# A change to a kernel

A Trainium2 kernel in raw Bass. Each change is traced through the code before it is run; then its result is given, and at the end why.

## The inputs

From the reference program:

~~~python
D_MODEL = 1024
BATCH = 1
SEQ = 256
DEPTH = 2
ROPE_THETA = 10000.0
MLA_HEADS = 8
MLA_NOPE_DIM = 64
MLA_ROPE_DIM = 32
MLA_V_DIM = 64
MLA_Q_RANK = 768
MLA_KV_RANK = 256
Q_BLOCK = 128
NSA_HEADS = 8
NSA_GROUPS = 2
NSA_HEADS_PER_GROUP = NSA_HEADS // NSA_GROUPS
NSA_HEAD_DIM = 64
CMP_BLOCK = 32
CMP_STRIDE = 16
CMP_HIDDEN = 2 * NSA_HEAD_DIM
SEL_BLOCK = 64
SEL_TOPN = 16
WINDOW = 512
NSA_Q_CHUNK = 64
FORCE_SCORE = 1e9
PEER_HEADS = 8
PEER_KEY_DIM = 128
PEER_N_KEYS = 128
PEER_N_EXPERTS = PEER_N_KEYS * PEER_N_KEYS
PEER_TOPK = 16
PEER_TOKEN_CHUNK = 128
DEEPNORM_ALPHA = (2 * DEPTH) ** 0.25
DEEPNORM_BETA = (8 * DEPTH) ** -0.25
LN_EPS = 1e-5
RMS_EPS = 1e-6
NEG_BIG = -1e30
MLA_MIX = MLA_HEADS * MLA_V_DIM
NSA_MIX = NSA_HEADS * NSA_HEAD_DIM
IN_WIDTHS = (MLA_Q_RANK, MLA_KV_RANK, MLA_ROPE_DIM, NSA_MIX,
             6 * NSA_GROUPS * NSA_HEAD_DIM, 3 * NSA_HEADS, 2 * D_MODEL)
IN_WIDTH = sum(IN_WIDTHS)
kernel_name = "hybrid_mla_nsa_peer_deepnorm"
~~~

The reference program's inputs, by name, type and shape:

~~~text
x: float32 [1, 256, 1024]
positions: int32 [1, 256]
ln_in_g: float32 [1024]
ln_in_b: float32 [1024]
w_in: float32 [2, 1024, 4408]
mla_q_norm: float32 [2, 768]
mla_w_uq: float32 [2, 768, 768]
mla_kv_norm: float32 [2, 256]
mla_w_ukv: float32 [2, 256, 1024]
nsa_cmp_k_pe: float32 [2, 32, 64]
nsa_cmp_k_w1: float32 [2, 2048, 128]
nsa_cmp_k_w2: float32 [2, 128, 64]
nsa_cmp_v_pe: float32 [2, 32, 64]
nsa_cmp_v_w1: float32 [2, 2048, 128]
nsa_cmp_v_w2: float32 [2, 128, 64]
w_branch_mla: float32 [2, 512, 1024]
w_branch_nsa: float32 [2, 512, 1024]
w_out: float32 [2, 1024, 1024]
ln1_g: float32 [2, 1024]
ln1_b: float32 [2, 1024]
peer_w_query: float32 [2, 1024, 1024]
peer_sub_keys: float32 [2, 8, 2, 128, 64]
peer_u: float32 [2, 16384, 1024]
peer_v: float32 [2, 16384, 1024]
ln2_g: float32 [2, 1024]
ln2_b: float32 [2, 1024]
~~~

## The kernel

This version passes the check below. Parts that the changes do not touch are left out, as marked.

~~~python
from contextlib import ExitStack
import numpy as np
import concourse.bass as bass
from concourse import mybir
F32 = mybir.dt.float32
F32R = mybir.dt.float32r
I32 = mybir.dt.int32
U32 = mybir.dt.uint32
BF16 = mybir.dt.bfloat16
ALU = mybir.AluOpType
ACT = mybir.ActivationFunctionType
AX = mybir.AxisListType
P = 128
SEQ, D, DEPTH = 256, 1024, 2
TT = SEQ // P
DK = D // P
# ... lines 17 to 24 left out
NKEYS, TOPK = 128, 16
# ... lines 26 to 44 left out
SLOTS = 4
N_LAT, N_UQ, N_UKV, N_B, N_A, N_MG, N_BR, N_OUT, N_PQ = 8, 6, 2, 4, 8, 16, 8, 8, 8
MG_EARLY = 2
T_LAT = 0
T_UQ = T_LAT + N_LAT
# ... lines 50 to 54 left out
T_BR = T_MG2 + N_MG - MG_EARLY
MG_TILE = [T_MG + c for c in range(MG_EARLY)] + [T_MG2 + c for c in range(N_MG - MG_EARLY)]
T_OUT = T_BR + N_BR
T_PQ = T_OUT + N_OUT
FRONT = T_PQ + N_PQ
T_U = FRONT
T_V = T_U + NKEYS
NT = T_V + NKEYS
TURNS = NT // SLOTS
AHEAD = 3
assert NT % SLOTS == 0 and FRONT % SLOTS == 0
# ... lines 66 to 79 left out
W_UQ, W_UKV, W_A, W_OUT, W_V = range(5)
NWIDE = 5
R_LAT, R_LN1, R_LN2 = TT, TT + 1, 2 * TT + 1
OPEN = 1
# ... lines 84 to 87 left out
    tt, i = divmod(u, len(UNITS))
    kind, hg = UNITS[i]
    tr = [X_AT + u] if tt == 0 else [X_AT + 6 + 2 * (u - 6), X_AT + 7 + 2 * (u - 6)]
    return kind, hg, tt, tt * 4 + O_OF[i], tr
def place_of(u, h):
# ... lines 93 to 98 stand in the diff
        self.apart = apart
    def link(self, ins):
        ins.then_inc(self.sem, 1)
        self.n += 1
        self.eng.wait_ge(self.sem, self.base + self.n)
        if self.apart is not None:
            self.eng.sem_inc(self.apart, 1)
# ... lines 106 to 108 left out
    def settle(self):
        self.eng.wait_ge(self.sem, self.base + self.n)
        if self.apart is not None:
            self.eng.sem_inc(self.apart, 1)
    def end(self):
        assert self.n == self.per_pass, (self.n, self.per_pass)
def build(nc, t, out):
    with ExitStack() as ctx:
        def sem(name):
            return ctx.enter_context(nc.semaphore(name))
        base = 16512
        def at(name, shape, dt, offset):
            return nc.alloc_sbuf_tensor_at(name, shape, dt, offset=base + offset)
        K = 1024
        big = at("big", [P, NKEYS // JB, SEQ // TB, JB, TB], F32, 0)
# ... lines 124 to 127 left out
        pqT = at("pqT", [P, HEADS, SEQ], F32, 0)
        q_tok = at("q_tok", [P, TT, HEADS, QKD], F32, 16 * K)
        k_tok = at("k_tok", [P, TT, HEADS, QKD], F32, 22 * K)
        v_mla = at("v_mla", [P, TT, HEADS, VDIM], F32, 28 * K)
        keys = at("keys", [P, HEADS, NKEYS], F32, 24 * K)
# ... lines 133 to 138 stand in the diff
        v_win = at("v_win", [P, TT, GW], F32, 55 * K)
        v_sel = at("v_sel", [P, TT, GW], F32, 56 * K)
        cmp_tok = at("cmp_tok", [P, TT, 2, GROUPS, 2, HD], F32, 57 * K)
        rope_a = at("rope_a", [P, ROT * HD], F32, 61 * K)
        rope_b = at("rope_b", [P, ROT * HD], F32, 61 * K + 3584)
# ... lines 144 to 155 left out
        scr = at("scr", [P, 16, 2 * NKEYS], F32, 112 * K)
        o = 128 * K
        xs = at("xs", [P, TT, D], F32, o)
        xT_hi = at("xT_hi", [P, DK, SEQ], F32R, o + 8 * K)
        xT_lo = at("xT_lo", [P, DK, SEQ], F32R, o + 16 * K)
        hot_i = at("hot_i", [P, HOTS, 4, P], F32, o + 8 * K)
        hot_j = at("hot_j", [P, HOTS, 4, P], F32, o + 16 * K)
        w_hi = at("w_hi", [P, SLOTS, SEQ], F32R, o + 16 * K)
        w_lo = at("w_lo", [P, SLOTS, SEQ], F32R, o + 20 * K)
        raw = at("raw", [P, SLOTS, 1024], F32, o + 24 * K)
        lo = at("lo", [P, SLOTS, 1024], F32R, o + 24 * K)
        hi = at("hi", [P, SLOTS, 1024], F32R, o + 40 * K)
# ... lines 168 to 194 left out
        r_s = small("r_s", [P, 2, NKEYS])
        r_s2 = small("r_s2", [P, 2, NKEYS])
# ... lines 197 to 225 left out
        pos_f = small("pos_f", [P, TT])
        freq = small("freq", [P, 48])
        ang = at("ang", [P, 4, TT, 48], F32, 112 * K)
        warm = small("warm", [P, 2])
        acc = ctx.enter_context(nc.psum_tensor("acc", [P, 2, 512], F32))
# ... lines 231 to 236 stand in the diff
        acc_ready = sem("acc_ready")
        acc_read = [sem("acc_read0"), sem("acc_read1")]
        tr_ready = sem("tr_ready")
        tr_read = [sem("tr_read0"), sem("tr_read1")]
        wide_ready = sem("wide_ready")
# ... lines 242 to 289 left out
        w_hi_done = sem("w_hi_done")
        w_lo_done = sem("w_lo_done")
# ... lines 292 to 300 left out
        def _(sp):
            for free in slot_free:
                sp.sem_inc(free, OPEN)
            sp.dma_start(pos_i[:], t["positions"]).then_inc(pos_loaded, 16)
            sp.dma_start(freq[:], t["freq"].partition_broadcast(P)).then_inc(pos_loaded, 16)
            for tt in range(TT):
                sp.dma_start(xs[:, tt], t["x"][:, tt]).then_inc(x_loaded[tt], 16)
            def load(l, src, first, turns, skip=0):
                with sp.Fori(0, turns) as q:
                    for s in range(SLOTS):
# ... lines 311 to 325 stand in the diff
            for c in range(2):
                sp.wait_ge(x_ready, last + 2 + c + 1)
                sp.dma_start(out[:, 1, 512 * c:512 * c + 512], xs[:, 1, 512 * c:512 * c + 512]).then_inc(stored, 16)
            sp.wait_ge(stored, 48)
        @block.gpsimd
        def _(pool):
# ... lines 332 to 355 left out
            for l in range(DEPTH):
                pool.wait_ge(slot_free[SLOTS - 1], OPEN + l * TURNS)
# ... lines 358 to 360 left out
                for first, chunks in ((0, range(1, 6)), (6, range(7, 8))):
                    for c in chunks:
                        pool.wait_ge(sq_done, l * N_LAT + c + 1)
                        nc.gpsimd.tensor_tensor(sq[:, first], sq[:, first], sq[:, c], ALU.add).then_inc(sq_sum, 1)
                        pool.wait_ge(sq_sum, l * 6 + (c if first == 0 else 6))
                rsqrt(5 * l + R_LAT, 0, 2 * TT)
                pool.wait_ge(slot_free[(T_MG - 1) % SLOTS], OPEN + l * TURNS + (T_MG - 1) // SLOTS + 1)
# ... lines 368 to 373 left out
                for tt in range(TT):
                    rsqrt(5 * l + R_LN1 + tt, tt, tt + 1)
                pool.wait_ge(tr_read[X_PK % 2], OPEN + l * (NTR // 2) + NTR // 2)
                pool.wait_ge(slot_free[(T_V - 1) % SLOTS], OPEN + l * TURNS + (T_V - 1) // SLOTS + 1)
                pool.sem_inc(apart, 1)
                with pool.Fori(0, NG // HOTS) as i:
                    for e in range(HOTS):
                        pool.wait_ge(acc_ready, l * NREADY + (R_G + 1 - HOTS) + (i * HOTS + e))
                        toks = picksT[:, 0, bass.ds(i * (4 * HOTS) + 4 * e, 4)].unsqueeze(2).broadcast_to([P, 4, P])
                        nc.gpsimd.tensor_tensor(hot_i[:, e], iota[:].unsqueeze(1).broadcast_to([P, 4, P]), toks,
                                                ALU.subtract).then_inc(differences_ready, 1)
                pool.wait_ge(w_lo_done, l * NKEYS + 48)
                for r in range(2):
                    pool.dma_start(ln_par[:, r], t["ln"][l * 2 + 2, r].partition_broadcast(P)).then_inc(ln_loaded, 16)
                for tt in range(TT):
                    rsqrt(5 * l + R_LN2 + tt, tt, tt + 1)
        @block.scalar
        def _(act):
# ... lines 392 to 399 stand in the diff
                act.wait_ge(tr_ready, l * NTR + i + 1)
                nc.scalar.activation(dst, src, ACT.Identity).then_inc(tr_read[i % 2], 1)
            def warm_up(func, n):
                nc.scalar.activation(warm[:, 1:2], warm[:, 0:1], func).then_inc(warm_step, 1)
                act.wait_ge(warm_step, n)
            act.wait_ge(consts_ready, 1)
            nc.scalar.activation(ident_r[:], ident[:], ACT.Identity).then_inc(masks_ready, 1)
            nc.scalar.activation(causal_r[:], causal[:], ACT.Identity).then_inc(masks_ready, 1)
            for l in range(DEPTH):
                warm_up(ACT.Gelu, l * 2 + 1)
                def transposed_hi(first, tt, dst):
                    for cg in range(2):
                        if tt == 0:
                            act.wait_ge(tr_ready, l * NTR + first + cg + 1)
                            src = tr[:, cg]
                        else:
                            act.wait_ge(wide_x_ready, l * 4 + (2 if first == X_XT2 else 0) + cg + 1)
                            src = wide[:, 0, 512 * cg:512 * cg + 512]
                        nc.scalar.activation(dst(2 * tt + cg), src.rearrange("p (c t) -> p c t", c=4),
                                             ACT.Identity).then_inc(tr_hi, 1)
                def xT_part(g):
                    tt, cg = divmod(g, 2)
                    return xT_hi[:, 4 * cg:4 * cg + 4, tt * P:(tt + 1) * P]
                split_hi(l, 0, 0)
                transposed_hi(X_XT, 0, xT_part)
                for n in range(1, AHEAD):
                    split_hi(l, 0, n)
# ... lines 427 to 431 left out
                for c in range(N_LAT):
                    tile_used(l, (T_LAT + c) // SLOTS, (T_LAT + c) % SLOTS)
# ... lines 434 to 436 left out
                    nc.scalar.activation(cq_hi[:, c], acc[:, c % 2, :SEQ], ACT.Identity,
                                         scale=lat_g[:, c:c + 1]).then_inc(lat_hi, 1)
                    tile_step(l, T_LAT + c)
                for n in range(T_UQ, T_UKV):
                    tile_step(l, n)
                n = T_UKV - 1
                tile_used(l, n // SLOTS, n % SLOTS)
                for tt in range(TT):
                    nc.scalar.activation(ngate[:, tt], acc[:, tt, 2 * GW + ROPE:WB], ACT.Sigmoid).then_inc(ngate_ready, 1)
                for n in range(T_UKV, T_MG):
                    tile_step(l, n)
                def gate_copy(c, split=True):
                    n, use = MG_TILE[c], MG_USE[c]
                    tile_used(l, n // SLOTS, n % SLOTS)
                    nc.scalar.activation(gates[:, c], acc[:, use % 2, :SEQ], ACT.Identity).then_inc(acc_read[use % 2], 1)
                    if split:
                        tile_step(l, n)
                for c in range(MG_EARLY):
                    gate_copy(c)
                for n in range(T_A, T_MG2):
                    tile_step(l, n)
                for c in range(MG_EARLY, 4):
                    gate_copy(c)
                def heads_copy(i, part, width, bank, scale=1.0):
                    act.wait_ge(tr_ready, l * NTR + i + 1)
                    nc.scalar.activation(part, tr[:width, bank].rearrange("p (h t) -> p h t", h=4), ACT.Identity,
                                         scale=scale).then_inc(tr_read[bank], 1)
                for first, dst in ((X_Q, qT), (X_K, kT)):
# ... lines 465 to 475 left out
                nc.scalar.activation(hid_n[:nb, 1], wide[:nb, 1, :P], ACT.Gelu).then_inc(hid_ready, 1)
# ... lines 477 to 487 left out
                def copy_o(oi):
# ... lines 489 to 491 left out
                    nc.scalar.activation(oT_hi[:, i // 2, 2 * (i % 2):2 * (i % 2) + 2, tt * P:(tt + 1) * P],
                                         acc[:, bank, :256].rearrange("p (c t) -> p c t", c=2), ACT.Identity).then_inc(o_hi, 1)
# ... lines 494 to 536 left out
                for q in range(4):
                    tile_step(l, T_BR + 4 + q)
                    act.wait_ge(mix_sum, l * 4 + q + 1)
                    nc.scalar.activation(xT_hi[:, 2 * q:2 * q + 2], mix[:, q % 2, 0].rearrange("p (f t) -> p f t", f=2),
                                         ACT.Identity).then_inc(mix_hi, 1)
# ... lines 542 to 544 left out
                tile_step(l, T_PQ - 1)
                transposed_hi(X_XT2, 1, xT_part)
                warm_up(ACT.Gelu, l * 2 + 2)
                with act.Fori(0, N_PQ // SLOTS) as i:
                    for e in range(SLOTS):
                        tile_used(l, (i + (T_PQ + e) // SLOTS), (T_PQ + e) % SLOTS)
                        nc.scalar.activation(pqT[:, i * SLOTS + e], acc[:, e % 2, :SEQ],
                                             ACT.Identity).then_inc(acc_read[e % 2], 1)
                        split_hi(l, (i + (T_PQ + e + AHEAD) // SLOTS), (T_PQ + e + AHEAD) % SLOTS)
                for c in range(4):
                    act.wait_ge(acc_ready, l * NREADY + R_SCR + 2 * c + 1)
                    ins = nc.scalar.activation(scr[:, 4 * c:4 * c + 4, 0:P],
                                               score_bank(acc, wide, c, 0).rearrange("p (u n) -> p u n", u=4), ACT.Identity)
# ... lines 558 to 561 left out
                def gelu_tile(i, e):
                    n = T_U + e
                    tile_used(l, (i * 2 + n // SLOTS), n % SLOTS)
                    nc.scalar.activation(big[:, i * 2 + e // JB, :, e % JB], acc[:, e % 2, :SEQ].rearrange("p (g t) -> p g t", t=TB),
                                         ACT.Gelu).then_inc(acc_read[e % 2], 1)
                def after_gelu(i, e):
                    n = T_U + e + AHEAD
                    split_hi(l, (i * 2 + n // SLOTS), n % SLOTS)
# ... lines 570 to 574 left out
                with act.Fori(1, NKEYS // 8 - 1) as i:
# ... lines 576 to 578 left out
                for e in range(8):
                    gelu_tile(NKEYS // 8 - 1, e)
# ... lines 581 to 583 left out
                    if e < 7:
                        after_gelu(NKEYS // 8 - 1, e)
# ... lines 586 to 593 left out
                with act.Fori(0, NG // HOTS - 1) as i:
# ... lines 595 to 604 left out
                after_gelu(NKEYS // 8 - 1, 7)
                def split_w_hi(i, c, s):
                    nc.scalar.activation(w_hi[:, s].rearrange("p (g t) -> p g t", t=TB), big[:, i + c // JB, :, c % JB],
                                         ACT.Identity).then_inc(w_hi_done, 1)
                for b in range(2):
# ... lines 610 to 629 stand in the diff
                dve.wait_ge(tr_ready, l * NTR + i + 1)
                nc.vector.tensor_copy(dst, src).then_inc(tr_read[i % 2], 1)
            def statistics(tt, chain):
                for c in range(2):
                    chain.link(nc.vector.bn_stats(stats[:, tt, c], xs[:, tt, 512 * c:512 * c + 512]))
                dve.sem_inc(apart, 1)
                chain.link(nc.vector.bn_aggr(mv[:, tt], stats[:, tt].rearrange("p c s -> p (c s)")))
            def normalise(tt, nth, loads, chain, meanwhile=None):
                nc.vector.tensor_scalar(var[:, tt:tt + 1], mv[:, tt, 1:2], LN_EPS, None, ALU.add).then_inc(var_ready, 1)
                dve.wait_ge(ln_loaded, loads)
                chain.link(nc.vector.scalar_tensor_tensor(out=xs[:, tt], in0=xs[:, tt], scalar=mv[:, tt, 0:1],
                                                          in1=ln_par[:, 0], op0=ALU.subtract, op1=ALU.mult))
                if meanwhile is not None:
                    meanwhile()
                dve.wait_ge(rstd_ready, nth + 1)
# ... lines 645 to 648 left out
            dve.sem_inc(mixed_ready, OPEN)
# ... lines 650 to 658 left out
            nc.vector.tensor_tensor(next_b[:, G16:], ident[:, G16:], ident[:, :P - G16], ALU.subtract).then_inc(whole_ready, 1)
            nc.vector.tensor_scalar(minus_iota[:], iota[:], -1.0, None, ALU.mult).then_inc(whole_ready, 1)
            nc.vector.tensor_scalar(ones_b[:], iota[:], 0.0, 1.0, ALU.mult, ALU.add).then_inc(whole_ready, 1)
            for l in range(DEPTH):
                st = Steps(dve, dve_step, l * DVE_STEPS, DVE_STEPS)
                def transposed_lo(layer, nth, g):
                    tt, cg = divmod(g, 2)
                    dve.wait_ge(tr_hi, layer * 8 + nth * 4 + g + 1)
                    src = tr[:, cg] if tt == 0 else wide[:, 0, 512 * cg:512 * cg + 512]
                    part = (slice(None), slice(4 * cg, 4 * cg + 4), slice(tt * P, (tt + 1) * P))
                    nc.vector.tensor_tensor(xT_lo[part], src.rearrange("p (c t) -> p c t", c=4), xT_hi[part].bitcast(F32),
                                            ALU.subtract).then_inc(tr_read[cg] if tt == 0 else wide_x_read, 1)
                def rotate(dst, src, cos, sin, heads, width, tmp_a, tmp_b, release=None):
                    h = width // 2
                    a = tmp_a[:, :heads * width].rearrange("p (h d) -> p h d", d=width)
                    b = tmp_b[:, :heads * width].rearrange("p (h d) -> p h d", d=width)
                    full = [P, heads, width]
                    half = [P, heads, h]
                    st.link(nc.vector.tensor_tensor(a, src, cos.unsqueeze(1).broadcast_to(full), ALU.mult))
                    st.link(nc.vector.tensor_tensor(b[:, :, :h], src[:, :, h:], sin[:, :h].unsqueeze(1).broadcast_to(half), ALU.mult))
                    st.link(nc.vector.tensor_tensor(b[:, :, h:], src[:, :, :h], sin[:, h:].unsqueeze(1).broadcast_to(half), ALU.mult))
                    if release is not None:
# ... lines 681 to 685 left out
                split_lo(l, 0, 0)
                transposed_lo(l, 0, 2)
                transposed_lo(l, 0, 3)
                split_lo(l, 0, 1)
                split_lo(l, 0, 2)
# ... lines 691 to 708 left out
                for c in range(N_LAT):
                    dve.wait_ge(lat_hi, l * N_LAT + c + 1)
                    nc.vector.scalar_tensor_tensor(out=cq_lo[:, c], in0=acc[:, c % 2, :SEQ], scalar=lat_g[:, c:c + 1],
                                                   in1=cq_hi[:, c].bitcast(F32), op0=ALU.mult,
                                                   op1=ALU.subtract).then_inc(acc_read[c % 2], 1)
# ... lines 714 to 778 left out
                for tt in range(TT):
                    def release():
                        nc.vector.tensor_copy(v_win[:, tt], wide[:, tt, ROT * HD:]).then_inc(wide_read[tt], 1)
# ... lines 782 to 795 left out
                for c in range(2):
                    for par in range(2):
                        rows = slice(par * HD, par * HD + HD)
                        for g in range(GROUPS):
                            src = bass.AP(cmpT[rows, 2 * c + g].tensor, cmpT[rows, 2 * c + g].offset + par,
# ... lines 801 to 812 left out
                tile_step(l, MG_TILE[5])
# ... lines 814 to 824 left out
                for tt in range(TT):
                    e = cs[:, tt, :, :NCMP]
                    st.link(nc.vector.tensor_reduce(cst[:, tt, 0], e, AX.X, ALU.max))
                    nc.vector.tensor_tensor(e, e, cst[:, tt, 0].unsqueeze(2).broadcast_to(m3),
                                            ALU.subtract).then_inc(cmp_shifted, 1)
                tile_step(l, MG_TILE[6])
# ... lines 831 to 840 left out
                tile_step(l, MG_TILE[7])
# ... lines 842 to 844 left out
                def largest(u):
                    keys_n = (unit(u)[2] + 1) * P
                    dve.wait_ge(wide_ready, l * NU + u + 1)
                    nc.vector.tensor_reduce(negmax[:, u % 2], wide[:, u % 2].rearrange("p (h k) -> p h k", h=4)[:, :, :keys_n],
# ... lines 849 to 860 left out
                def copy_pT(u):
                    for kb, i in enumerate(unit(u)[4]):
                        if i % 2 == 1:
                            tr_copy(l, i, pT[:, u % 2, kb], tr[:, 1])
                def output_lo(oi):
# ... lines 866 to 869 left out
                    nc.vector.tensor_tensor(oT_lo[part], acc[:, bank, :256].rearrange("p (c t) -> p c t", c=2),
                                            oT_hi[part].bitcast(F32), ALU.subtract).then_inc(acc_read[bank], 1)
                def branch_out(c, dst):
                    n, b = T_BR + c, BR_USE[c] % 2
                    e, q = divmod(c, 4)
                    tile_used(l, n // SLOTS, n % SLOTS)
# ... lines 876 to 882 stand in the diff
                    if u + 1 < NU:
                        largest(u + 1)
                    if u + 8 < N_MG:
                        weights_out(u + 1)
                    copy_pT(u)
                    if u + 8 < N_MG:
                        tile_step(l, MG_TILE[u + 8])
# ... lines 890 to 897 left out
                def mixed_lo(q):
                    dve.wait_ge(mix_hi, l * 4 + q + 1)
                    nc.vector.tensor_tensor(xT_lo[:, 2 * q:2 * q + 2], mix[:, q % 2, 0].rearrange("p (f t) -> p f t", f=2),
                                            xT_hi[:, 2 * q:2 * q + 2].bitcast(F32), ALU.subtract).then_inc(mixed_ready, 1)
                for q in range(4):
# ... lines 903 to 916 stand in the diff
                        if tt == 0:
                            dve.wait_ge(half_ready, l * 2 + nth + 1)
                        else:
                            tile_used(l, last_tile // SLOTS, last_tile % SLOTS)
                        nc.vector.scalar_tensor_tensor(out=xs[:, tt], in0=xs[:, tt], scalar=ALPHA, in1=wide[:, tt],
                                                       op0=ALU.mult, op1=ALU.add).then_inc(wide_read[tt], 1)
# ... lines 923 to 929 stand in the diff
                transposed_lo(l, 1, 3)
                for n in range(T_PQ - AHEAD + 1, T_PQ):
                    tile_step(l, n)
                with dve.Fori(0, N_PQ // SLOTS) as i:
                    for e in range(SLOTS):
                        split_lo(l, (i + (T_PQ + e + AHEAD) // SLOTS), (T_PQ + e + AHEAD) % SLOTS)
                for c in range(4):
                    dve.wait_ge(acc_ready, l * NREADY + R_SCR + 2 * c + 2)
                    ins = nc.vector.tensor_copy(scr[:, 4 * c:4 * c + 4, P:],
                                                score_bank(acc, wide, c, 1).rearrange("p (u n) -> p u n", u=4))
# ... lines 940 to 946 left out
                dve.sem_inc(apart, 1)
                def route(i, turn, splits):
# ... lines 949 to 953 left out
                    stages = [
# ... lines 955 to 967 left out
                        [lambda: nc.vector.max_index(r_pos[:, 8:16], r_best[:, 8:16], r_c2[:]),
                         lambda: nc.vector.tensor_scalar(unit_gates, r_best[:], r_best[:, 0:1], None, ALU.subtract)],
# ... lines 970 to 981 left out
                    for g, stage in enumerate(stages):
# ... lines 983 to 989 left out
                def after_route(i, e):
                    n = T_U + e + AHEAD
                    split_lo(l, (i * 2 + n // SLOTS), n % SLOTS)
                after_route(0, 0)
                route(0, 0, (1, 2))
                with dve.Fori(0, NKEYS // 8 - 1) as i:
# ... lines 996 to 1004 left out
                after_route(NKEYS // 8 - 1, 3)
                tr_copy(l, X_PK, picksT[:, 0:2], tr[:, X_PK % 2].rearrange("p (k t) -> p k t", k=2))
                after_route(NKEYS // 8 - 1, 4)
                tr_copy(l, X_PK + 1, picksT[:, 2], tr[:, (X_PK + 1) % 2, :SEQ])
                for e in range(5, 7):
                    after_route(NKEYS // 8 - 1, e)
                tile_used(l, (T_V - 1) // SLOTS, (T_V - 1) % SLOTS)
                for b in range(2):
                    dve.wait_ge(tr_read[b], OPEN + l * (NTR // 2) + NTR // 2)
                dve.sem_inc(apart, 1)
                def gated_rows(i, e):
                    dve.wait_ge(apart_j_ready, l * NG + (i * HOTS + (e + 1)))
                    nc.vector.scalar_tensor_tensor(
                        out=hot_j[:, e % HOTS], in0=wide[:, e % HOTS // 2, 512 * (e % 2):512 * (e % 2) + 512].rearrange("p (t j) -> p t j", t=4),
# ... lines 1019 to 1027 left out
                with dve.Fori(0, NG // HOTS - 1) as i:
# ... lines 1029 to 1035 left out
                def split_w_lo(i, c, s):
                    dve.wait_ge(w_hi_done, l * NKEYS + (i * SLOTS + (c + 1)))
                    part = w_hi[:, s].bitcast(F32).rearrange("p (g t) -> p g t", t=TB)
                    nc.vector.tensor_tensor(w_lo[:, s].rearrange("p (g t) -> p g t", t=TB), big[:, i + c // JB, :, c % JB], part,
                                            ALU.subtract).then_inc(w_lo_done, 1)
                for b in range(2):
                    dve.wait_ge(acc_read[b], OPEN + l * (NACC // 2) + NACC // 2)
                for j in range(AHEAD):
# ... lines 1044 to 1062 stand in the diff
                pe_.wait_ge(acc_read[use % 2], OPEN + l * (NACC // 2) + use // 2)
            def tr_free(l, use):
                pe_.wait_ge(tr_read[use % 2], OPEN + l * (NTR // 2) + use // 2)
            def wide_free(l, use):
                for tt in range(TT):
                    pe_.wait_ge(wide_read[tt], OPEN + l * NWIDE + use)
            def columns_tile(s, xh, xl, bank):
                for k in range(DK):
                    c = slice(k * P, (k + 1) * P)
                    dst = acc[:, bank, :SEQ]
                    mm(dst, lo[:, s, c], xh[:, k], start=k == 0, stop=False)
# ... lines 1074 to 1085 stand in the diff
                elif last:
                    ins.then_inc(half_ready, 1)
            for free in (*acc_read, *tr_read, *wide_read):
                pe_.sem_inc(free, OPEN)
            pe_.wait_ge(consts_ready, 1)
            pe_.wait_ge(masks_ready, 2)
            for l in range(DEPTH):
                def transpose_x(first, nth, use):
                    for g in range(4):
                        tt, cg = divmod(g, 2)
                        pe_.wait_ge(x_ready, 4 * nth + g + 1)
                        if tt == 0:
                            tr_free(l, first + cg)
                            dst, done = tr[:, cg], tr_ready
                        else:
                            if cg == 0:
                                pe_.wait_ge(wide_read[0], OPEN + l * NWIDE + use)
                            dst, done = wide[:, 0, 512 * cg:512 * cg + 512], wide_x_ready
# ... lines 1104 to 1107 left out
                def xT_written(first, nth):
                    for b in range(2):
                        pe_.wait_ge(tr_read[b], OPEN + l * (NTR // 2) + first // 2 + 1)
                    pe_.wait_ge(wide_x_read, 2 * nth + 2)
                transpose_x(X_XT, 2 * l, W_UQ)
                xT_written(X_XT, 2 * l)
                for c in range(N_LAT):
                    n = T_LAT + c
                    acc_free(l, A_LAT + c)
                    tile_ready(l, n // SLOTS, n % SLOTS)
                    columns_tile(n % SLOTS, xT_hi, xT_lo, c % 2)
                def square_sums():
                    pe_.wait_ge(sq_sum, l * 6 + 6)
                    for b in range(2):
                        acc_free(l, A_RMS + b)
                        for tt in range(TT):
                            ins = mm(acc[:, b, tt:tt + 1], sq[:, 6 * b, tt * P:(tt + 1) * P], ones[:, 0:1], start=True, stop=True)
# ... lines 1125 to 1128 left out
                for c in range(N_UQ):
                    n = T_UQ + c
                    latent_ready(c)
                    tile_ready(l, n // SLOTS, n % SLOTS)
                    rows_tile(n % SLOTS, cq_hi[:, c], cq_lo[:, c], c == 0, c == N_UQ - 1, 384, (0, 384))
# ... lines 1134 to 1137 left out
                for q in range(N_B):
                    n = T_B + q
                    tile_ready(l, n // SLOTS, n % SLOTS)
                    s = n % SLOTS
                    for kk in range(2):
                        k = 2 * q + kk
                        c = slice(kk * WB, (kk + 1) * WB)
                        for tt in range(TT):
                            tok = slice(tt * P, (tt + 1) * P)
                            dst = acc[:, tt, :WB]
                            mm(dst, xT_lo[:, k, tok], hi[:, s, c], start=k == 0, stop=False)
                            mm(dst, xT_hi[:, k, tok], lo[:, s, c], start=False, stop=False)
                            ins = mm(dst, xT_hi[:, k, tok], hi[:, s, c], start=False, stop=k == DK - 1)
                    ins.then_inc(slot_free[s], 1)
# ... lines 1152 to 1169 left out
                def transpose_heads(use, sources, rows):
                    tr_free(l, use)
                    pe_.sem_inc(apart, 1)
# ... lines 1173 to 1194 left out
                pe_.wait_ge(wide_read[1], OPEN + l * NWIDE + W_OUT)
# ... lines 1196 to 1200 left out
                def transpose_hid(c):
                    tr_free(l, X_HT + c)
                    pe_.sem_inc(apart, 1)
# ... lines 1204 to 1236 left out
                def scores(u):
                    kind, hg, tt, oi, trs = unit(u)
                    keys_n = (tt + 1) * P
                    if u < 2:
                        pe_.wait_ge(wide_read[u], OPEN + l * NWIDE + W_OUT)
                    else:
                        pe_.wait_ge(exp_ready, l * NU + u - 1)
                    tok = slice(tt * P, (tt + 1) * P)
# ... lines 1245 to 1269 left out
                def outputs(u):
                    kind, hg, tt, oi, trs = unit(u)
                    bank = O_USE[oi] % 2
                    first = kind != "win"
# ... lines 1274 to 1280 left out
                    if kind == "sel":
# ... lines 1282 to 1284 left out
                        for dst, p in zip(both, pairs(pcT[:NCMP, 4 * hg:4 * hg + 4, tt * P:(tt + 1) * P])):
                            mm(dst, vc[:NCMP, hg], p, start=True, stop=False, skip_group_check=True)
                        first = False
                    for kb, use in enumerate(trs):
                        pe_.wait_ge(tr_read[use % 2], OPEN + l * (NTR // 2) + use // 2 + 1)
                    for kb in range(tt + 1):
                        last = kind != "sel" and kb == tt
                        pt = pT[:, u % 2, kb].rearrange("p (h t) -> p h t", h=4)
                        if kind == "mla":
                            for h in range(4):
                                ins = mm(out(h), v_mla[:, kb, 4 * hg + h], pt[:, h], start=kb == 0 and h < 2, stop=last,
                                         skip_group_check=True)
                        else:
                            v = (v_sel if kind == "sel" else v_win)[:, kb, hg * HD:(hg + 1) * HD]
                            for dst, p in zip(both, pairs(pt)):
                                ins = mm(dst, v, p, start=False, stop=last, skip_group_check=True)
                    if kind != "sel":
                        ins.then_inc(acc_ready, 1)
                def branch_tile(c):
                    n, bank = T_BR + c, BR_USE[c] % 2
                    s = n % SLOTS
                    acc_free(l, BR_USE[c])
                    tile_ready(l, n // SLOTS, s)
                    for f in range(2):
                        for k in range(4):
                            w = slice(k * 256 + f * P, k * 256 + f * P + P)
                            dst = acc[:, bank, f * SEQ:(f + 1) * SEQ]
                            mm(dst, lo[:, s, w], oT_hi[:, c // 4, k], start=k == 0, stop=False)
                            mm(dst, hi[:, s, w], oT_lo[:, c // 4, k], start=False, stop=False)
                            ins = mm(dst, hi[:, s, w], oT_hi[:, c // 4, k], start=False, stop=k == 3)
                    ins.then_inc(slot_free[s], 1)
# ... lines 1316 to 1336 left out
                    branch_tile(c)
                wide_free(l, W_OUT)
                for k in range(N_OUT - SLOTS):
                    n = T_OUT + k
                    pe_.wait_ge(mixed_ready, OPEN + l * 4 + k // 2 + 1)
# ... lines 1342 to 1352 stand in the diff
                with pe_.Fori(0, N_PQ // SLOTS) as i:
                    for e in range(SLOTS):
                        s, q = (T_PQ + e) % SLOTS, (T_PQ + e) // SLOTS
                        pe_.wait_ge(acc_read[e % 2], OPEN + l * (NACC // 2) + (i * 2 + (A_PQ + e) // 2))
                        tile_ready(l, (i + q), s)
                        columns_tile(s, xT_hi, xT_lo, e % 2)
# ... lines 1359 to 1361 left out
                for c in range(4):
# ... lines 1363 to 1365 left out
                    elif c == 1:
                        wide_free(l, W_V)
                    for r in range(4):
                        for p in range(2):
                            rows = slice(p * HD, (p + 1) * HD)
                            tt, h = divmod(4 * c + r, HEADS)
                            ins = mm(score_bank(acc, wide, c, p)[:, r * P:(r + 1) * P], pqT[rows, h, tt * P:(tt + 1) * P], keys[rows, h],
# ... lines 1373 to 1375 left out
                def u_tile(i, e):
                    s, q = (T_U + e) % SLOTS, (T_U + e) // SLOTS
                    pe_.wait_ge(acc_read[e % 2], OPEN + l * (NACC // 2) + (i * 4 + (A_U + e) // 2))
                    tile_ready(l, (i * 2 + q), s)
                    columns_tile(s, xT_hi, xT_lo, e % 2)
                def apart_j(tt, i, e, fresh):
                    dst = wide[:, e // 2, 512 * (e % 2):512 * (e % 2) + 512].rearrange("p (t j) -> p t j", t=4)
                    ins = mm(dst, places_b[:, tt], next_b[:, bass.ds(i * (4 * HOTS) + 4 * e, 4)].unsqueeze(2).broadcast_to([P, 4, P]),
                             start=fresh, stop=not fresh, skip_group_check=True)
                    if fresh:
                        ins = mm(dst, ones_b[0:1], minus_iota[0:1].unsqueeze(1).broadcast_to([1, 4, P]),
                                 start=False, stop=True, skip_group_check=True)
                    ins.then_inc(apart_j_ready, 1)
                with pe_.Fori(0, NKEYS // 8 - 1) as i:
                    for e in range(8):
                        u_tile(i, e)
                for e in range(8):
                    u_tile(NKEYS // 8 - 1, e)
# ... lines 1394 to 1399 left out
                    if e == 6:
                        pe_.wait_ge(whole_ready, 4 + l + 1)
                        wide_free(l, W_V)
                        for q in range(HOTS):
                            apart_j(0, 0, q, True)
                def gates_of(i, e):
# ... lines 1406 to 1408 left out
                    for r in range(4):
                        ins = mm(acc[:, e % 2, r * P:(r + 1) * P], hot_i[:, e, r], hot_j[:, e, r], start=True, stop=True)
                    ins.then_inc(acc_ready, 1)
                def step(i, nxt, fresh=False):
                    for e in range(HOTS):
                        gates_of(i, e)
                        if nxt is not None:
                            apart_j(*nxt, e, fresh)
                half = NG // HOTS // TT
                with pe_.Fori(0, half - 1) as i:
                    step(i, (0, i + 1))
                step(half - 1, (1, 0), True)
                with pe_.Fori(half, 2 * half - 1) as i:
                    step(i, (1, i - (half - 1)))
                step(2 * half - 1, None)
                pe_.sem_inc(apart, 1)
                def v_tile(i, e, first, last, tts=range(TT)):
                    s, q = (T_V + e) % SLOTS, (T_V + e) // SLOTS
                    pe_.wait_ge(w_lo_done, l * NKEYS + (i * SLOTS + (e + 1)))
                    tile_ready(l, (i + q), s)
                    rows_tile(s, w_hi[:, s], w_lo[:, s], first, last, 512, (0, 512), tts)
                for e in range(SLOTS):
                    v_tile(0, e, e == 0, False)
                with pe_.Fori(1, NKEYS // SLOTS - 1) as i:
# ... lines 1433 to 1440 stand in the diff
    L = DEPTH
    w_in = a["w_in"]
    def columns(w, first, width=P):
        part = w[:, first:first + width]
        return part.reshape(-1, P, width).transpose(1, 0, 2).reshape(P, -1)
    front = np.zeros((L, FRONT, P, 1024), np.float32)
    for l in range(L):
# ... lines 1448 to 1450 left out
        for c in range(N_LAT):
            front[l, T_LAT + c] = columns(w, c * P)
        for c in range(N_UQ):
            front[l, T_UQ + c, :, :HEADS * QKD] = a["mla_w_uq"][l, c * P:(c + 1) * P]
        for c in range(N_UKV):
            front[l, T_UKV + c] = a["mla_w_ukv"][l, c * P:(c + 1) * P]
        for q in range(N_B):
            front[l, T_B + q, :, :2 * WB] = columns(wb[q * 2 * P:(q + 1) * 2 * P], 0, WB)
        for k in range(N_A):
            front[l, T_A + k] = wa[k * P:(k + 1) * P]
        for c in range(N_MG):
            front[l, MG_TILE[c]] = columns(w, C_MG + c * P)
        for q in range(4):
            front[l, T_BR + 2 * q] = columns(a["w_branch_mla"][l], q * 256, 256)
            front[l, T_BR + 2 * q + 1] = columns(a["w_branch_nsa"][l], q * 256, 256)
        for k in range(N_OUT):
            front[l, T_OUT + k] = a["w_out"][l, k * P:(k + 1) * P]
        for h in range(N_PQ):
            front[l, T_PQ + h] = columns(a["peer_w_query"][l], h * P)
    def odd_even(x, width):
        return x.reshape(L, 16, 2, HD, width).transpose(0, 2, 3, 1, 4).reshape(L, P, 16, width)
    got = {
# ... lines 1473 to 1477 left out
        "front": front,
# ... lines 1479 to 1482 left out
        "sub_keys": a["peer_sub_keys"].transpose(0, 2, 4, 1, 3).reshape(L, P, HEADS, NKEYS),
        "peer_u": a["peer_u"].reshape(L, P, NKEYS, DK, P).transpose(0, 2, 4, 3, 1).reshape(L, NKEYS, P, 1024),
        "peer_v": a["peer_v"].reshape(L, P, NKEYS, D).transpose(0, 2, 1, 3),
# ... lines 1486 to 1499 left out
~~~

## The check

Each version is built for the chip and then run in the instruction-level simulator with its race detector on. The run must end, and the outputs must be finite and agree with the reference within bounds. A version can fail by a data race, a semaphore race, a deadlock, NaN or inf, wrong values, a read of memory that it has not written, or a refusal by the build. The simulator fills memory that was never written with NaN and refuses most reads of bytes that still belong to an earlier tile. The race detector takes semaphore waits and drains, with what follows from them, as order. Queue order serves between TensorE's matmuls and transposes, except in the row-tile case below; on another engine it does not order a compute instruction's write after an earlier compute instruction's read, whatever the distance. It also counts as data races, when nothing orders them, two engines on one PSUM bank and 32-partition quadrant, reads included; two matmuls from different row tiles of one tiling mode into one bank and quadrant; and two Pool instructions in which different Q7 cores both read or both write the same 16 partitions, the cores being counted from each operand's start partition. A wait on an engine's compute instruction covers its earlier compute instructions. Most reads of SBUF or PSUM bytes last written under another tensor's name are refused, padding included.

## Change 1, to the kernel above

~~~diff
--- before.py
+++ after.py
@@ -93,6 +93,10 @@
     return h if unit(u)[0] == "mla" else 2 * (h % 2) + h // 2
 def score_bank(acc, wide, c, p):
     return acc[:, p] if c % 2 == 0 else wide[:, c // 2, 512 * p:512 * p + 512]
+OWN = (T_PQ - 1, NT - 1)
+def nth_split(n):
+    first = n // SLOTS * SLOTS
+    return first + (0, 2, 3, 1)[n - first] if first + SLOTS - 1 in OWN else n
 class Steps:
     def __init__(self, eng, sem, base, per_pass, apart=None):
         self.eng, self.sem, self.base, self.per_pass, self.n = eng, sem, base, per_pass, 0
@@ -133,6 +137,9 @@
         qT = at("qT", [P, HEADS, SEQ], F32, 32 * K)
         kT = at("kT", [P, HEADS, SEQ], F32, 40 * K)
         ln_par = at("ln_par", [P, 2, D], F32, 40 * K)
+        own_raw = at("own_raw", [P, 1024], F32, 32 * K)
+        own_lo = at("own_lo", [P, 1024], F32R, 32 * K)
+        own_hi = at("own_hi", [P, 1024], F32R, 36 * K)
         rot = at("rot", [P, TT, ROT, HD], F32, 48 * K)
         y_mla = at("y_mla", [P, 4, 512], F32, 16 * K)
         mix = at("mix", [P, 2, 2, 512], F32, 48 * K)
@@ -231,6 +238,7 @@
         tr = ctx.enter_context(nc.psum_tensor("tr", [P, 2, 512], F32))
         wide = ctx.enter_context(nc.psum_tensor("wide", [P, TT, 1024], F32))
         loaded = [sem(f"loaded{s}") for s in range(SLOTS)]
+        own_loaded = sem("own_loaded")
         hi_done = sem("hi_done")
         lo_done = sem("lo_done")
         slot_free = [sem(f"slot_free{s}") for s in range(SLOTS)]
@@ -311,15 +319,39 @@
                         turn = l * TURNS + (q + first // SLOTS)
                         sp.wait_ge(slot_free[s], OPEN + turn)
                         sp.dma_start(raw[:, s], src[l, q * SLOTS + (skip + s)]).then_inc(loaded[s], 16)
+            def load_tile(l, n, src):
+                s = n % SLOTS
+                sp.wait_ge(slot_free[s], OPEN + l * TURNS + n // SLOTS)
+                sp.dma_start(raw[:, s], src).then_inc(loaded[s], 16)
+            def load_past_own(l, first):
+                for n in range(first, first + SLOTS):
+                    if n == first + SLOTS - 1:
+                        sp.wait_ge(slot_free[SLOTS - 1], OPEN + l * TURNS + n // SLOTS)
+                        sp.sem_inc(loaded[SLOTS - 1], 16)
+                    load_tile(l, n, t["front"][l, n])
             for l in range(DEPTH):
-                load(l, t["front"], 0, T_BR // SLOTS)
+                if l == 0:
+                    load(l, t["front"], 0, T_BR // SLOTS)
+                else:
+                    load_past_own(l, T_LAT)
+                    load(l, t["front"], SLOTS, T_BR // SLOTS - 1, SLOTS)
                 for c in range(N_BR):
                     n = T_BR + c
                     sp.wait_ge(slot_free[n % SLOTS], OPEN + l * TURNS + n // SLOTS)
                     sp.dma_start(raw[:, n % SLOTS], t["front"][l, T_BR + 2 * (c % 4) + c // 4]).then_inc(loaded[n % SLOTS], 16)
-                load(l, t["front"], T_OUT, (FRONT - T_OUT) // SLOTS, T_OUT)
+                for n in range(T_OUT, T_OUT + SLOTS):
+                    load_tile(l, n, t["front"][l, n])
+                sp.dma_start(own_raw[:], t["front"][l, T_PQ - 1]).then_inc(own_loaded, 16)
+                for n in range(T_OUT + SLOTS, T_PQ - 1):
+                    load_tile(l, n, t["front"][l, n])
+                load_past_own(l, T_PQ)
+                load(l, t["front"], T_PQ + SLOTS, 1, T_PQ + SLOTS)
                 load(l, t["peer_u"], T_U, NKEYS // SLOTS)
-                load(l, t["peer_v"], T_V, NKEYS // SLOTS)
+                load(l, t["peer_v"], T_V, NKEYS // SLOTS - 1)
+                sp.wait_ge(w_lo_done, l * NKEYS + 48)
+                sp.dma_start(own_raw[:], t["peer_v"][l, NKEYS - 1]).then_inc(own_loaded, 16)
+                for n in range(NT - SLOTS, NT - 1):
+                    load_tile(l, n, t["peer_v"][l, n - T_V])
             last = 2 * TT * (2 * DEPTH)
             sp.wait_ge(x_ready, last + 2)
             sp.dma_start(out[:, 0], xs[:, 0]).then_inc(stored, 16)
@@ -392,8 +424,14 @@
             def split_hi(l, q, s):
                 act.wait_ge(loaded[s], (l * TURNS + q + 1) * 16)
                 nc.scalar.activation(hi[:, s], raw[:, s], ACT.Identity).then_inc(hi_done, 1)
+            def split_own_hi(l, nth):
+                act.wait_ge(own_loaded, (l * 2 + nth + 1) * 16)
+                nc.scalar.activation(own_hi[:], own_raw[:], ACT.Identity).then_inc(hi_done, 1)
             def tile_step(l, n):
-                split_hi(l, (n + AHEAD) // SLOTS, (n + AHEAD) % SLOTS)
+                if n + AHEAD != T_PQ - 1:
+                    split_hi(l, (n + AHEAD) // SLOTS, (n + AHEAD) % SLOTS)
+                if n + AHEAD == T_PQ - SLOTS:
+                    split_own_hi(l, 0)
             def tile_used(l, q, s):
                 act.wait_ge(slot_free[s], OPEN + l * TURNS + q + 1)
             def tr_copy(l, i, dst, src):
@@ -610,20 +648,35 @@
                     act.wait_ge(acc_read[b], OPEN + l * (NACC // 2) + NACC // 2)
                 for j in range(AHEAD):
                     split_w_hi(0, j, j)
-                with act.Fori(0, NKEYS // SLOTS - 1) as i:
+                def split_both_hi(i, e):
+                    n = T_V + e + AHEAD
+                    split_hi(l, (i + n // SLOTS), n % SLOTS)
+                    split_w_hi(i, e + AHEAD, n % SLOTS)
+                with act.Fori(0, NKEYS // SLOTS - 2) as i:
                     for e in range(SLOTS):
-                        n = T_V + e + AHEAD
-                        split_hi(l, (i + n // SLOTS), n % SLOTS)
-                        split_w_hi(i, e + AHEAD, n % SLOTS)
-                split_hi(l, TURNS - 1, SLOTS - 1)
+                        split_both_hi(i, e)
+                for e in range(SLOTS):
+                    split_both_hi(NKEYS // SLOTS - 2, e)
+                    if e == 1:
+                        split_own_hi(l, 1)
                 split_w_hi(0, NKEYS - 1, SLOTS - 1)
         @block.vector
         def _(dve):
             def split_lo(l, q, s):
                 dve.wait_ge(hi_done, l * NT + q * SLOTS + s + 1)
                 nc.vector.tensor_tensor(lo[:, s], raw[:, s], hi[:, s].bitcast(F32), ALU.subtract).then_inc(lo_done, 1)
+            def split_lo_of(l, n):
+                s = n % SLOTS
+                dve.wait_ge(hi_done, l * NT + nth_split(n) + 1)
+                if n in OWN:
+                    nc.vector.tensor_tensor(own_lo[:], own_raw[:], own_hi[:].bitcast(F32), ALU.subtract).then_inc(lo_done, 1)
+                else:
+                    nc.vector.tensor_tensor(lo[:, s], raw[:, s], hi[:, s].bitcast(F32), ALU.subtract).then_inc(lo_done, 1)
             def tile_step(l, n):
-                split_lo(l, (n + AHEAD) // SLOTS, (n + AHEAD) % SLOTS)
+                if n + AHEAD != T_PQ - 1:
+                    split_lo_of(l, n + AHEAD)
+                if n + AHEAD == T_PQ - SLOTS:
+                    split_lo_of(l, T_PQ - 1)
             def tile_used(l, q, s):
                 dve.wait_ge(slot_free[s], OPEN + l * TURNS + q + 1)
             def tr_copy(l, i, dst, src):
@@ -876,7 +929,8 @@
                     dve.wait_ge(gates_ready, l * 4 + q + 1)
                     nc.vector.tensor_tensor(dst.rearrange("p (f t) -> p f t", f=2), acc[:, b].rearrange("p (f t) -> p f t", f=2),
                                             gates[:, 8 * e + 2 * q:8 * e + 2 * q + 2], ALU.mult).then_inc(acc_read[b], 1)
-                    tile_step(l, n)
+                    if e == 0:
+                        tile_step(l, n)
                 largest(0)
                 weights_out(0)
                 for u in range(NU):
@@ -903,14 +957,12 @@
                     if q >= 2:
                         dve.wait_ge(mixed_ready, OPEN + l * 4 + q - 1)
                     branch_out(4 + q, mix[:, q % 2, 1])
-                    if q > 0:
-                        mixed_lo(q - 1)
                     for use in (BR_USE[q], BR_USE[4 + q]):
                         dve.wait_ge(acc_read[use % 2], OPEN + l * (NACC // 2) + use // 2 + 1)
                     nc.vector.tensor_tensor(mix[:, q % 2, 0], y_mla[:, q], mix[:, q % 2, 1], ALU.add).then_inc(mix_sum, 1)
-                tile_step(l, T_OUT)
-                mixed_lo(3)
-                for n in range(T_OUT + 1, T_PQ - AHEAD):
+                    tile_step(l, T_BR + 4 + q)
+                    mixed_lo(q)
+                for n in range(T_OUT, T_PQ - AHEAD):
                     tile_step(l, n)
                 def add_and_norm(nth, last_tile, use, request, loads, meanwhile=None):
                     for tt in range(TT):
@@ -923,7 +975,7 @@
                         dve.wait_ge(wide_read[tt], OPEN + l * NWIDE + use + 1)
                         statistics(tt, st)
                         normalise(tt, 5 * l + request + tt, loads, st, meanwhile if tt == TT - 1 else None)
-                add_and_norm(0, T_PQ - 1, W_OUT, R_LN1, l * 64 + 64, lambda: transposed_lo(l, 1, 0))
+                add_and_norm(0, T_PQ - 2, W_OUT, R_LN1, l * 64 + 64, lambda: transposed_lo(l, 1, 0))
                 transposed_lo(l, 1, 1)
                 tile_step(l, T_PQ - AHEAD)
                 transposed_lo(l, 1, 2)
@@ -1044,19 +1096,28 @@
                     if j == AHEAD - 1:
                         after_route(NKEYS // 8 - 1, 7)
                     split_w_lo(0, j, j)
-                with dve.Fori(0, NKEYS // SLOTS - 1) as i:
+                with dve.Fori(0, NKEYS // SLOTS - 2) as i:
                     for e in range(SLOTS):
                         n = T_V + e + AHEAD
                         split_lo(l, (i + n // SLOTS), n % SLOTS)
                         split_w_lo(i, e + AHEAD, n % SLOTS)
-                split_lo(l, TURNS - 1, SLOTS - 1)
+                for e in range(SLOTS):
+                    c = NKEYS - 2 * SLOTS + e + AHEAD
+                    split_lo_of(l, T_V + c)
+                    split_w_lo(0, c, c % SLOTS)
+                    if c == NKEYS - SLOTS:
+                        split_lo_of(l, NT - 1)
                 split_w_lo(0, NKEYS - 1, SLOTS - 1)
-                add_and_norm(1, NT - 1, W_V, R_LN2, l * 64 + 96,
+                add_and_norm(1, NT - 2, W_V, R_LN2, l * 64 + 96,
                              (lambda: transposed_lo(l + 1, 0, 0)) if l + 1 < DEPTH else None)
                 st.end()
         @block.tensor
         def _(pe_):
             mm = nc.tensor.matmul
+            LAST_TURN = (0, 1, 3, 2)
+            def turn_ready(l, n):
+                pe_.wait_ge(lo_done, l * NT + nth_split(n) + 1)
+                return (own_hi, own_lo) if n in OWN else None
             def tile_ready(l, q, s):
                 pe_.wait_ge(lo_done, l * NT + q * SLOTS + s + 1)
             def acc_free(l, use):
@@ -1074,12 +1135,13 @@
                     mm(dst, hi[:, s, c], xl[:, k], start=False, stop=False)
                     ins = mm(dst, hi[:, s, c], xh[:, k], start=False, stop=k == DK - 1)
                 ins.then_inc(slot_free[s], 1)
-            def rows_tile(s, ah, al, first, last, width, offsets, tts=range(TT)):
+            def rows_tile(s, ah, al, first, last, width, offsets, tts=range(TT), hi_lo=None):
+                w_hi_part, w_lo_part = hi_lo if hi_lo is not None else (hi[:, s], lo[:, s])
                 for tt in tts:
                     tok = slice(tt * P, (tt + 1) * P)
-                    for k, (a, w) in enumerate(((al, hi), (ah, lo), (ah, hi))):
+                    for k, (a, w) in enumerate(((al, w_hi_part), (ah, w_lo_part), (ah, w_hi_part))):
                         for h, off in enumerate(offsets):
-                            ins = mm(wide[:, tt, 512 * h:512 * h + width], a[:, tok], w[:, s, off:off + width],
+                            ins = mm(wide[:, tt, 512 * h:512 * h + width], a[:, tok], w[:, off:off + width],
                                      start=first and k == 0, stop=last and k == 2)
                 if TT - 1 in tts:
                     ins.then_inc(slot_free[s], 1)
@@ -1342,11 +1404,12 @@
                     tile_ready(l, n // SLOTS, n % SLOTS)
                     rows_tile(n % SLOTS, xT_hi[:, k], xT_lo[:, k], k == 0, False, 512, (0, 512))
                 for tt in range(TT):
-                    for k in range(N_OUT - SLOTS, N_OUT):
+                    for s in LAST_TURN:
+                        k = N_OUT - SLOTS + s
                         n = T_OUT + k
                         pe_.wait_ge(mixed_ready, OPEN + l * 4 + k // 2 + 1)
-                        tile_ready(l, n // SLOTS, n % SLOTS)
-                        rows_tile(n % SLOTS, xT_hi[:, k], xT_lo[:, k], False, k == N_OUT - 1, 512, (0, 512), (tt,))
+                        buffers = turn_ready(l, n)
+                        rows_tile(s, xT_hi[:, k], xT_lo[:, k], False, s == LAST_TURN[-1], 512, (0, 512), (tt,), buffers)
                 transpose_x(X_XT2, 2 * l + 1, W_OUT + 1)
                 xT_written(X_XT2, 2 * l + 1)
                 pe_.sem_inc(apart, 1)
@@ -1433,8 +1496,11 @@
                     for e in range(SLOTS):
                         v_tile(i, e, False, False)
                 for tt in range(TT):
-                    for e in range(SLOTS):
-                        v_tile(NKEYS // SLOTS - 1, e, False, e == SLOTS - 1, (tt,))
+                    for s in LAST_TURN:
+                        n = NT - SLOTS + s
+                        pe_.wait_ge(w_lo_done, l * NKEYS + (n - T_V) + 1)
+                        buffers = turn_ready(l, n)
+                        rows_tile(s, w_hi[:, s], w_lo[:, s], False, s == LAST_TURN[-1], 512, (0, 512), (tt,), buffers)
 DVE_STEPS = 74
 ROUTE_STEPS = 25
 def lay_out(a):
~~~

### Trace

**1. The hunks, in order.**
- `OWN = (T_PQ - 1, NT - 1)` and `nth_split`: the split order inside those two turns is permuted.
- New SBUF names: `own_raw`/`own_lo` at 32K–36K, `own_hi` at 36K–40K. `qT` is `[P, 8, 256]` F32 at 32K, so it spans 32K–40K.
- New semaphore `own_loaded`.
- SP: `load_tile`, `load_past_own` (adds `sp.sem_inc(loaded[3], 16)`), and two DMAs into `own_raw` per layer.
- ACT: `split_own_hi`, a changed `tile_step`, and the V loop shortened by one turn with an unrolled tail.
- DVE: `split_lo_of` and `tile_step`.
- DVE: `branch_out` steps only for `e == 0`; `mixed_lo(q)` and `tile_step(l, T_BR+4+q)` move into the q loop.
- DVE: `add_and_norm` waits on `T_PQ - 2` and `NT - 2`; the V tail is unrolled.
- PE: `LAST_TURN`, `turn_ready`, `rows_tile(hi_lo=)`, and both last turns run as slots 0, 1, 3, 2.

**2. Numbers.** The front holds 8+6+2+4+8+16+8+8+8 = 68 tiles, so T_BR=44, T_OUT=52, T_PQ=60, T_U=68, T_V=196, NT=324, TURNS=81. OWN = (59, 323), both slot 3.

`nth_split` maps 56→56, 57→58, 58→59, 59→57, so the order is 56, 59, 57, 58. Likewise 320, 323, 321, 322.

**3. Split order, w_out.** Do ACT, DVE and PE count alike?
- ACT `tile_step(53)` has n+3=56: it splits 56 (`hi_done` 57) and then own (58).
- `tile_step(54)` gives 57 (59), `tile_step(55)` gives 58 (60), `tile_step(56)` gives nothing, and `tile_step(57)` gives 60 (61).
- DVE waits `nth_split(n)+1` = 57, 58 (for tile 59), 59, 60, in that same order. Its loop is `range(52, 57)`.
- PE `turn_ready` waits on `lo_done` with the same function.

The counts agree, with 324 splits per layer. The ACT callers for n=52..58 are left out.

**4. Split order, V.**
- ACT's `Fori(0, 30)` ends at i=29, e=3: n=202, turn 79, slot 2, tile 318.
- The tail with i=30 splits 319, then 320 (own follows at `e == 1`), 321, 322.
- DVE's tail has c = 120+e+3 = 123..126, tiles 319..322, with own after `c == 124`.
- `split_w_lo(0, 123, 3)` reads `big[:, 123 // JB, :, 123 % JB]`. The old form, i=30 and c=3, is the same when JB=4, which the retained `split_w_hi(0, NKEYS - 1, ...)` indexing implies. Its wait is `w_hi_done` 124 in both forms.

ACT and DVE orders match.

**5. `w_hi[:, 3]` for j=127.** The removed `split_hi(l, 80, 3)` waited on `loaded[3]`, which carried `slot_free[3]`: PE had finished tile 319, which reads `w_hi[:, 3]`. Is that order lost?
- ACT first runs `split_hi` of tile 322, waiting `loaded[2]` ≥ 81·16.
- SP issued that DMA after `slot_free[2]` ≥ 1+80, which covers tile 318 only.
- Earlier in SP's stream the last wait on slot 3 was for loading tile 319: `slot_free[3]` ≥ 1+79, which covers tile 315.
- Tiles 320, 321, 322 wait for 316, 317, 318.
- ACT's other waits are `own_loaded`, issued behind `w_lo_done` 48, and nothing later.

After that `split_w_hi(0, NKEYS - 1, SLOTS - 1)` writes `w_hi[:, 3]` with no wait, and `split_w_hi` contains none. PE's `v_tile` for tile 319 (i=30, e=3) reads `w_hi[:, 3]` in `rows_tile`. No wait of ACT reaches past PE's tile 318.

DVE's `split_w_lo(0, 123, 3)` also reads `w_hi[:, 3]`. ACT's knowledge of DVE comes through PE's tile 318, which waited `w_lo_done` 123 (j=122) and `lo_done` 319. The j=123 read is increment 124, so it is not covered either. The write of j=127 is therefore unordered against two readers of j=123.

`split_w_lo(0, 127, 3)` writes `w_lo[:, 3]` behind `w_hi_done` 128 and `hi_done` waits only, so it too is unordered against PE's tile 319. This is a data race on every schedule, at the end of layer 0.

**6. First `own_raw` DMA over `qT`.** It is issued after `load_tile(55)`, which waits `slot_free[3]` ≥ 1+13, meaning tile 51, the last branch tile. A wait on PE's instruction covers its earlier ones. The `scores` loop stands before the final `branch_tile(c)`, and tile 51 consumes the last `oT`, so PE's reads of `qT` are covered. ACT's writes of `qT` precede those reads.

`own_hi` is written behind `own_loaded` and inherits the same order.

**7. Names.** `own_raw` is written by the DMA and `own_hi` by ACT. `own_lo` is written by DVE in place over `own_raw`, behind `hi_done`, the count raised by ACT's read of `own_raw`. PE reads `own_lo` and `own_hi` behind `lo_done`. Each name is written before its first read, with the same F32 and F32R dtypes as `raw`/`lo`/`hi`.

**8. Second `own_raw` DMA over `big`.** `big` starts at 0 and holds 128·256·4 = 128K, which is 1K per j with 4 j per leading index. Bytes 32K–40K are j=32..39. The wait `w_lo_done` ≥ 48 covers DVE's reads through j=47, and ACT's through `w_hi_done`. SP has in fact passed `slot_free[3]` for tile 315 by then, so that overwrite is ordered.

**9. `loaded[3]` bookkeeping.** Turn 14 has no DMA in slot 3.
- For n=63, SP waits `slot_free[3]` ≥ 1+15. PE's `rows_tile(3, ...)` at tt=1 for tile 59 supplies that count.
- SP then adds 16 (224→240), and the DMA brings 256 = (15+1)·16, the value ACT waits for.
- No wait for 240 remains, because `tile_step(56)` skips it.
- The wait for 224 (tile 55) precedes PE's use of 55 and hence the increment.
- For layer 1, n=3 waits 1+81, the count goes 80·16→81·16, and the DMA reaches 82·16 as `split_hi(1, 0, 3)` requires.

The totals are consistent and each wait is met only by its own DMA's full count.

**10. Last turns on PE.** The order is 0, 1, 3, 2, with stop and `half_ready` on s=2. DVE's `tile_used` for 58 waits `slot_free[2]` ≥ 1+15, raised by the last matmul. The Trainium skill's "TensorE: Matmul & The Clock Gate" states that matmuls end in program order, so `wide[:, 1]` is complete. `mixed_ready` for k=7 needs 1+4, which `mixed_lo(3)` gives. For V, s=3 waits `w_lo_done` 128, which DVE reaches without needing PE's last turn.

**11. The q loop.** Is there a cycle?
- DVE raises `mix_sum`, then `tile_step(48+q)` waits for `hi_done` of tile 51+q, which ACT splits before waiting on `mix_sum`.
- Tile 51+q needs slot tile 47+q used, which precedes `branch_out(4+q)` of tile 48+q.
- PE's tile 51 needs its lo split from q=0, which is issued after `branch_out(4)`.
- `mixed_lo(q)` waits `mix_hi` q+1, which ACT raises after `mix_sum`.

Every wait has a producer upstream. Reuse of `mix[:, q % 2]` stays behind the `mixed_ready` wait for q ≥ 2.

**12. Weighing.** The front of layer 0 traces clean: counts, `qT` reuse and the q loop. The first fault met is step 5. Removing `split_hi(l, TURNS - 1, SLOTS - 1)` also removed the only path from `slot_free[3]` of tile 319 to ACT. The write of `w_hi[:, 3]` for j=127 is then unordered against the DVE and PE reads for j=123. Wrong values could follow from it, but the missing order holds on every schedule and the detector should report it first. The forecast is a data race in layer 0's V tail.

Verdict before the run: it fails with a data race (chance of passing: 4 in 100).

### Result

The version failed with a data race.

~~~text
RaceCondition: Single-core race (core 0)
WRITE(w_hi_91) without proper synchronization with prior op READ(w_hi_91) which is DVE instruction #1248, but this WRITE is only synchronized with DVE instructions through #1246.
Prior Instruction I-3374 : DVE TensorTensor wait:S[w_hi_done]>=124 out=[dt.float32r@w_lo_92_set+768:[[1024, 128], [1, 256]]] in=[dt.float32@big_49_set+30732:[[32768, 128], [16, 64], [1, 4]], dt.float32@w_hi_91_set+768:[[1024, 128], [1, 256]]] op=AluOpType.subtract  update:S[w_lo_done]++1
Current Instruction I-1539 : ACT Activation out=[dt.float32r@w_hi_91_set+768:[[1024, 128], [1, 256]]] in=[dt.float32@big_49_set+31756:[[32768, 128], [16, 64], [1, 4]], 0, 1, 0] func=ActivationFunctionType.Identity  update:S[w_hi_done]++1
~~~

## Trying a fix

Step 5 found this fault. ACT's unsynchronised write reads `big` at 31756, j=127; DVE #1248, waiting `w_hi_done` 124, reads `w_hi[:, 3]` for j=123. Coverage stops at #1246. ACT must wait until PE has used tile 319, which also protects `w_lo[:, 3]`.

~~~diff
--- before.py
+++ after.py
@@ -660,4 +660,5 @@
                     if e == 1:
                         split_own_hi(l, 1)
+                tile_used(l, TURNS - 2, SLOTS - 1)
                 split_w_hi(0, NKEYS - 1, SLOTS - 1)
         @block.vector
~~~

The wait asks for `slot_free[3]` at `OPEN + l * TURNS + 80`, raised by PE's tile 319 after `w_lo_done` 124. It covers both readers of `w_hi[:, 3]`, and `w_hi_done` 128 passes the order to DVE's `w_lo[:, 3]` write. Tile 319 needs nothing later from ACT, so no cycle appears. The next increment, tile 323's, follows the wait. The remaining risk is a fault in layer 1 or in left-out lines. Chance of passing: 87 in 100.

The patched version passed the check.

The patched version passed the check; no chip ran it. This is a cure: ACT's j=127 write now follows PE's tile 319, and with it both readers of j=123. It adds no more order than the unchanged kernel had at this write, and gives up only ACT's running ahead of tile 319 there; the early split of the last tile stays. No run tested the change's other hunks alone.

## Why change 1 failed

The check's rule decides the case: only semaphore waits and drains, with what follows from them, order two engines. Before the change, `split_hi(l, TURNS - 1, SLOTS - 1)` protected this write, because its load had waited for the slot's release by PE.

A chip would be exposed too: the Trainium skill's "Trainium Architecture — The Big Picture" states that engines synchronize only through semaphores, so j=127's values could replace j=123's during the read.

The trace in hindsight. Step 5 decided it, naming the removed wait, and ACT's j=127 write with DVE's j=123 read, the pair reported. Its PE-side races on `w_hi[:, 3]` and `w_lo[:, 3]` were not reported; the patched version orders both.

Step 3 rested on left-out ACT callers, and step 6 on the partly printed attention loop. Steps 4 and 8 inferred JB=4, which the message's access pattern on `big` confirms. The pass bears out steps 3, 6 to 9 and 11 for the simulator only.

To carry over. When a call is removed or redirected to another buffer, list the waits it carried and check whether any later access, on that engine or on one that waits for it, relied on them. Here a weight tile's `loaded` wait also guarded the reuse of the `w_hi` slot with the same index.
